# A change to a kernel

A Trainium2 kernel in raw Bass. Each change is traced through the code before it is run; then its result is given, and at the end why.

## The inputs

From the reference program:

~~~python
D_MODEL = 2048
BATCH = 1
SEQ = 256
DEPTH = 1
CHUNK = 64
ROPE_THETA = 10000.0
NORM_EPS = 1e-6
NEG_INF = -1e30
SWA_WINDOW = 128
SWA_WIN_CHUNKS = SWA_WINDOW // CHUNK
SWA_HEADS = 16
SWA_KV_HEADS = 4
SWA_HEAD_DIM = 64
SWA_WIDTH = SWA_HEADS * SWA_HEAD_DIM
MLA_HEADS = 8
MLA_Q_RANK = 512
MLA_KV_RANK = 512
MLA_NOPE_DIM = 128
MLA_ROPE_DIM = 64
MLA_V_DIM = 128
MLA_QK_DIM = MLA_NOPE_DIM + MLA_ROPE_DIM
MLA_WIDTH = MLA_HEADS * MLA_V_DIM
Q_BLOCK = 128
MIX_WIDTH = SWA_WIDTH + MLA_WIDTH
IN_SIZES = (SWA_WIDTH, SWA_KV_HEADS * SWA_HEAD_DIM, SWA_KV_HEADS * SWA_HEAD_DIM,
            MLA_Q_RANK, MLA_KV_RANK, MLA_ROPE_DIM)
IN_COLS = 1024 + 256 + 256 + 512 + 512 + 64
D_FF = 5632
MAX_OFFSET_CHUNKS = 1024
kernel_name = "hybrid_swa_sink_mla_macaron_layer"
_drawn_inputs = setup_inputs
def setup_inputs(seed: int = 0) -> dict:
    key = jax.random.key(seed)
    ks = jax.random.split(key, 32)
    f32 = jnp.float32
    def w(k, shape, fan_in):
        return jax.random.normal(k, shape, f32) * (fan_in ** -0.5)
    def gain(k, n):
        return 1.0 + 0.05 * jax.random.normal(k, (DEPTH, n), f32)
    x = jax.random.normal(ks[0], (BATCH, SEQ, D_MODEL), f32)
    offsets = jax.random.randint(ks[1], (BATCH, 1), 0, MAX_OFFSET_CHUNKS, dtype=jnp.int32) * CHUNK
    positions = (offsets + jnp.arange(SEQ, dtype=jnp.int32)[None, :]).astype(jnp.int32)
    return {
        "x": x,
        "positions": positions,
        "g_pre_ffn1": gain(ks[2], D_MODEL),
        "w_gate1": w(ks[3], (DEPTH, D_MODEL, D_FF), D_MODEL),
        "w_up1": w(ks[4], (DEPTH, D_MODEL, D_FF), D_MODEL),
        "w_down1": w(ks[5], (DEPTH, D_FF, D_MODEL), D_FF),
        "g_post_ffn1": gain(ks[6], D_MODEL),
        "g_pre_mix": gain(ks[7], D_MODEL),
        "w_in": w(ks[8], (DEPTH, D_MODEL, IN_COLS), D_MODEL),
        "attn_sinks": 0.5 * jax.random.normal(ks[9], (DEPTH, SWA_HEADS), f32),
        "g_q_a": gain(ks[10], MLA_Q_RANK),
        "w_q_b": w(ks[11], (DEPTH, MLA_Q_RANK, MLA_HEADS * MLA_QK_DIM), MLA_Q_RANK),
        "g_kv_a": gain(ks[12], MLA_KV_RANK),
        "w_kv_b": w(ks[13], (DEPTH, MLA_KV_RANK, MLA_HEADS * (MLA_NOPE_DIM + MLA_V_DIM)), MLA_KV_RANK),
        "g_out_a": gain(ks[14], SWA_WIDTH),
        "g_out_b": gain(ks[15], MLA_WIDTH),
        "w_out": w(ks[16], (DEPTH, MIX_WIDTH, D_MODEL), MIX_WIDTH),
        "g_post_mix": gain(ks[17], D_MODEL),
        "g_pre_ffn2": gain(ks[18], D_MODEL),
        "w_gate2": w(ks[19], (DEPTH, D_MODEL, D_FF), D_MODEL),
        "w_up2": w(ks[20], (DEPTH, D_MODEL, D_FF), D_MODEL),
        "w_down2": w(ks[21], (DEPTH, D_FF, D_MODEL), D_FF),
        "g_post_ffn2": gain(ks[22], D_MODEL),
        "g_final": gain(ks[23], D_MODEL),
    }
def setup_inputs(seed=0):
    import zlib
    import numpy as np
    out = dict(_drawn_inputs(seed))
    spreads = {}
    factors = {'attn_sinks': 8.0, 'g_post_ffn2': 3.582}
    for name, (base, spread) in spreads.items():
        noise = np.random.default_rng([zlib.crc32(name.encode()), seed]).standard_normal(out[name].shape)
        drawn = base * np.exp(spread * noise) if base else spread * noise
        out[name] = __import__('jax').numpy.asarray(drawn.astype(out[name].dtype))
    for name, factor in factors.items():
        out[name] = (out[name] * factor).astype(out[name].dtype)
    return out
~~~

## The kernel

This version passes the check below. Parts that the changes do not touch are left out, as marked.

~~~python
from contextlib import ExitStack
import numpy as np
import concourse.bass as bass
from concourse import mybir
F32 = mybir.dt.float32
F32R = mybir.dt.float32r
BF16 = mybir.dt.bfloat16
I32 = mybir.dt.int32
ALU = mybir.AluOpType
ACT = mybir.ActivationFunctionType
AX = mybir.AxisListType
P = 128
D = 2048
TOK = 256
NT = TOK // P
FF = 5632
CHUNK = 64
EPS = 1e-6
NEG = -1e30
COLS = 512
KT = 2
SLOTS = 4
KD = D // P
# ... lines 24 to 26 left out
FCH = FF // COLS
DN_UNITS = KF // KT
DCH = D // COLS
QH, KVH, HD = 16, 4, 64
GRP = QH // KVH
MH, NOPE, ROPE_D, VD = 8, 128, 64, 128
# ... lines 33 to 45 left out
GAIN_ROWS = _n
# ... lines 47 to 49 left out
MIX = {}
def _mix_chunks():
    m = 0
    names = ["q0", "q1", "kv", "kr", "cq", "ckv", "qb0", "qb1", "qb2", "kvb0", "kvb1", "kvb2", "kvb3",
             "oa0", "oa1", "oa2", "oa3", "ob0", "ob1", "ob2", "ob3"]
# ... lines 55 to 61 stand in the diff
GROUPS = [
    ("qa0", 18, 20), ("qa1", 18, 20), ("qa2", 25, 27), ("qa3", 25, 27), ("ka0", 32, 34), ("ka1", 32, 34),
    ("kr", 35, 36), ("s0", 37, 38), ("cq0", 38, 39), ("s1", 39, 40), ("o0", 39, 40), ("cq1", 40, 41),
    ("s2", 41, 42), ("o1", 41, 42), ("s3", 43, 44), ("o2", 43, 44), ("s4", 45, 46), ("o3", 45, 46),
# ... lines 66 to 72 left out
CUT_GROUPS = [n for n, _, _ in GROUPS if n[:2] in ("cq", "ck", "oa", "ob")]
STEPS = [("swa", s // NT, s % NT) for s in range(KVH * NT)]
# ... lines 75 to 78 left out
def step_shape(s):
    kind, _, t = STEPS[s]
    return (2, 2 * P) if kind == "mla" and t == 1 else (4, P)
PRE = D // P // 2
HID = COLS // P // 2
# ... lines 84 to 88 left out
GROUP = {n: G_MIX + i for i, (n, _, _) in enumerate(GROUPS)}
# ... lines 90 to 94 left out
CUT = {n: C_MIX + i for i, n in enumerate(CUT_GROUPS)}
ACT_MOVES = {"q0": 11, "q1": 19, "kv": 27, "kr": 28, "qb0": 46, "qb1": 48, "qb2": 50, "kvb0": 52,
             "kvb1": 54, "kvb2": 56, "kvb3": 58, "oa0": 62, "oa1": 66, "oa2": 70, "oa3": 74}
ACT_MOVED = {n: i + 1 for i, n in enumerate(ACT_MOVES)}
# ... lines 99 to 106 stand in the diff
    bodies = [("up_first", 1, GU_UNITS, 1), ("up", 1, GU_UNITS, FCH - 1), ("down_first", 1, DN_UNITS, 1),
              ("down", 1, DN_UNITS, DCH - 1), ("mix", 1, MIX_UNITS, 1)]
    bodies += [(n, 2, u, k) for n, _, u, k in bodies[:4]]
    plan, unit, uses, last, slot = {}, 0, [0] * SLOTS, [None] * SLOTS, 0
    for name, layer, length, times in bodies:
        slots = [(slot + j) % SLOTS for j in range(length)]
        plan[name, layer] = body = dict(n0=unit, length=length, slots=slots, uses=list(uses),
                                        per=[slots.count(s) for s in range(SLOTS)])
        for _ in range(times):
# ... lines 116 to 125 left out
def build(nc, x, positions, gains, g_post_ffn1, g_post_mix, g_post_ffn2, g_final, w_gate1, w_up1,
          w_down1, w_gate2, w_up2, w_down2, w_in, w_q_b, w_kv_b, w_out, attn_sinks, inv_freq, out):
    ctx = ExitStack()
    with ctx:
        def sb(name, shape, dt=F32):
            return ctx.enter_context(nc.sbuf_tensor(name, shape, dt))
        def overlay(region, *groups):
            made, widest = {}, 0
            for group in groups:
# ... lines 135 to 137 left out
                widest = max(widest, sum(int(np.prod(s[1:])) * (2 if d == BF16 else 4) for _, s, d in group))
            sb(region, [P, widest // 4])
            return made
        def sem(name):
            return ctx.enter_context(nc.semaphore(name))
        h = sb("h", [P, NT, D])
        w_raw = sb("w_raw", [P, SLOTS, KT * COLS])
        w_hi = sb("w_hi", [P, SLOTS, KT * COLS], F32R)
        w_lo = sb("w_lo", [P, SLOTS, KT * COLS], F32R)
        y = sb("y", [P, NT, D])
        glu = sb("glu", [P, 2, COLS])
        ident = sb("ident", [P, P])
        gain = sb("gain", [P, GAIN_ROWS])
        stat = sb("stat", [P, 108])
        newton = sb("newton", [P, 12])
# ... lines 153 to 158 left out
        two = overlay("region_x", [("xT_hi", [P, KD, TOK], F32R), ("xT_lo", [P, KD, TOK], F32R)],
                      [("post_gain", [P, D], F32), ("v_mla", [P, NT, MH, VD], F32), ("final_gain", [P, D], F32)])
        xT_hi, xT_lo, post_gain, v_mla, final_gain = (
            two[k] for k in ("xT_hi", "xT_lo", "post_gain", "v_mla", "final_gain"))
        one = overlay(
            "region_h",
            [("hT_hi", [P, KF, TOK], F32R), ("hT_lo", [P, KF, TOK], F32R)],
            [("latent", [P, 2, NT, RANK], F32), ("cT_hi", [P, 8, TOK], F32R), ("cT_lo", [P, 8, TOK], F32R),
# ... lines 167 to 169 left out
             ("qnT", [P, MH, TOK], F32), ("qrT", [P, MH // 2, TOK], F32), ("knT", [P, MH, TOK], F32),
# ... lines 171 to 174 left out
        kaT, v_shift, kr, kr_dup, krT, q_rope, qnT, qrT = (
            one[k] for k in ("kaT", "v_shift", "kr", "kr_dup", "krT", "q_rope", "qnT", "qrT"))
        knT, out_b, pT, rope_tmp, early, late_a, late_b = (
            one[k] for k in ("knT", "out_b", "pT", "rope_tmp", "early", "late_a", "late_b"))
        flat = lambda a: a[:].rearrange("p a b -> p (a b)")
        gain_rows = y[0:GAIN_ROWS, 1, D - P:D]
        turn = y[:, 0, 0:512].rearrange("p (i t n) -> p i t n", i=8, t=NT)
        q_raw, q_rot = y[:, :, 0:1024], y[:, :, 1024:2048]
        qb = y[:, :, 0:MH * QKD]
        kn = flat(qaT).rearrange("p (t h n) -> p t h n", t=NT, h=MH)
        out_a = flat(knT).rearrange("p (t n) -> p t n", t=NT)
        mix_gain = latent[:].rearrange("p a t n -> p (a t n)")
        square_a = out_b
        square_b = flat(qnT).rearrange("p (t n) -> p t n", t=NT)
        bank = ctx.enter_context(nc.psum_tensor("bank", [P, 8, 512], F32))
        SSQ_Y, SSQ_H, RS_Y, RS_H = 0, 8, 10, 12
        SSQ_C, RS_C = 14, 18
        SSQ_A, RS_A, SSQ_B, RS_B = 22, 24, 26, 28
        MX, NM, DS, SUM_Y = 32, 36, 40, 44
# ... lines 194 to 201 stand in the diff
        silu_done, glu_done = sem("silu_done"), sem("glu_done")
        group_done, group_hi, group_moved = sem("group_done"), sem("group_hi"), sem("group_moved")
        y_whole, y_squared, y_moved, h_ready, h_squared = (
            sem(n) for n in ("y_whole", "y_squared", "y_moved", "h_ready", "h_squared"))
        rms_ready, dve_step, pool_step = sem("rms_ready"), sem("dve_step"), sem("pool_step")
# ... lines 207 to 214 stand in the diff
        up0 = {layer: plan["up_first", layer]["n0"] for layer in (1, 2)}
        down0 = {layer: plan["down_first", layer]["n0"] for layer in (1, 2)}
        pre_group = {"h1": G_PRE1, "hm": G_PREM, "h2": G_PRE2}
        pre_cut = {"h1": C_PRE1, "hm": C_PREM, "h2": C_PRE2}
        h_count = {"hm": 0, "h2": 4, "hf": 8}
        h_squares = {"h1": 1, "hm": 2, "h2": 3, "hf": 4}
# ... lines 221 to 223 left out
        def columns(w, k0, col):
            return w[k0 * P:(k0 + KT) * P, bass.ds(col, COLS)].rearrange("(k p) n -> p k n", p=P)
        def mix_source(name, u):
# ... lines 227 to 229 left out
            at = {"q0": COL_Q, "q1": COL_Q + COLS, "kv": COL_KV, "cq": COL_CQ, "ckv": COL_CKV}
            if name in at:
                return columns(w_in, KT * u, at[name])
            if name[:2] == "qb":
                return columns(w_q_b, KT * u, COLS * j)
            if name[:3] == "kvb":
                return columns(w_kv_b, KT * u, COLS * j)
            return columns(w_out, KT * u + (8 if name[:2] == "ob" else 0), COLS * j)
        block = ctx.enter_context(nc.Block())
        @block.sync
        def _(sp):
            def load(b, j, source, c=0):
                s, back = b["slots"][j], b["back"][j]
                if back is not None:
# ... lines 244 to 260 stand in the diff
                        sp.dma_start(pos_i[:], positions.rearrange("(t p) -> p t", p=P)).then_inc(rope_loaded, 16)
                    sp.dma_start(freq[:], inv_freq.partition_broadcast(P)).then_inc(rope_loaded, 16)
                    sp.dma_start(sinks[:], attn_sinks.partition_broadcast(P)).then_inc(sinks_loaded, 16)
                with sp.Fori(0, FCH - 1) as c:
                    load_gate_up(plan["up", layer], COLS * c + COLS, c)
                for j in range(DN_UNITS):
                    load(plan["down_first", layer], j, columns(w_down, KT * j, 0))
                    if j == 4:
                        sp.wait_ge(units_used, down0[layer])
                        post = g_post_ffn1 if layer == 1 else g_post_ffn2
                        sp.dma_start(post_gain[:], post.partition_broadcast(P)).then_inc(post_loaded, 16)
                        if layer == 2:
                            sp.dma_start(final_gain[:], g_final.partition_broadcast(P)).then_inc(final_loaded, 16)
                with sp.Fori(0, DCH - 1) as c:
                    for j in range(DN_UNITS):
                        load(plan["down", layer], j, columns(w_down, KT * j, COLS * c + COLS), c)
                if layer == 2:
                    break
                for name, chunk in MIX.items():
                    for u in range(chunk["units"]):
                        m = chunk["first"] + u
                        load(plan["mix", 1], m, mix_source(name, u))
                        if m == 34:
                            sp.wait_ge(act_moved, ACT_MOVED["kv"])
                            sp.dma_start(v_shift[0:CHUNK, :], kav[CHUNK:P, 0, 256:512]).then_inc(v_shifted, 16)
                            sp.dma_start(v_shift[CHUNK:P, :], kav[0:CHUNK, 1, 256:512]).then_inc(v_shifted, 16)
                        if m == 72:
# ... lines 288 to 297 stand in the diff
                s, back = b["slots"][j], b["back"][j]
                act.wait_ge(raw_loaded[s], 16 * b["per"][s] * c + 16 * (b["uses"][s] + j // SLOTS + 1))
                if back is not None:
                    act.wait_ge(units_used, b["length"] * c + b["n0"] + j - back + 1)
                nc.scalar.activation(w_hi[:, s, :], w_raw[:, s, :], ACT.Copy).then_inc(hi_ready, 1)
            def group_to_hi(g, dst, g0):
                act.wait_ge(group_done, g + 1)
                for k in range(2):
                    last = nc.scalar.activation(dst[:, k, :], bank[:, group_bank(g), TOK * k:TOK * (k + 1)],
                                                ACT.Copy, scale=gain[:, g0 + k:g0 + k + 1])
                last.then_inc(group_hi, 1)
            def h_to_xT_hi(what, g):
# ... lines 310 to 316 stand in the diff
                    last = nc.scalar.activation(y[:, t, :], h[:, t, :], ACT.Square,
                                                accum_out=stat[:, SSQ_H + t:SSQ_H + t + 1])
                last.then_inc(h_squared, 1)
            def silu(layer, c):
                act.wait_ge(units_used, GU_UNITS * c + up0[layer] + UP_UNITS)
                for t in range(NT):
                    last = nc.scalar.activation(glu[:, t, :], bank[:, t, :], ACT.Silu,
                                                scale=stat[:, RS_H + t:RS_H + t + 1])
                last.then_inc(silu_done, 1)
            def hidden_hi(layer, c):
                for g in range(HID):
                    act.wait_ge(group_done, HID * c + hid_group[layer] + g + 1)
                    src = bank[:, group_bank(hid_group[layer] + g), :].rearrange("p (k t) -> p k t", k=2)
                    nc.scalar.activation(hT_hi[:, bass.ds(4 * c + 2 * g, 2), :], src, ACT.Copy).then_inc(group_hi, 1)
            def square_y(layer, c):
                for t in range(NT):
                    if t == 0:
                        act.wait_ge(y_whole, c + DCH * (layer - 1) + 1)
                    else:
                        act.wait_ge(units_used, DN_UNITS * c + down0[layer] + DN_UNITS)
                    nc.scalar.activation(glu[:, t, :], bank[:, t, :], ACT.Square,
                                         accum_out=stat[:, bass.ds(SSQ_Y + 4 * t + c, 1)]).then_inc(y_squared, 1)
            def square_mix(i):
                act.wait_ge(dve_moved, DVE_MOVED[f"ob{i}"])
                for t in range(NT):
                    last = nc.scalar.activation(pT[:, t, :], glu[:, t, :], ACT.Square,
                                                accum_out=stat[:, SSQ_Y + 4 * t + i:SSQ_Y + 4 * t + i + 1])
                last.then_inc(y_squared, NT)
            def ffn(layer, before_it):
# ... lines 346 to 354 stand in the diff
                    if j == 11:
                        act.wait_ge(rms_ready, RMS[f"h{layer}"])
                        silu(layer, 0)
# ... lines 358 to 366 left out
                for j in range(DN_UNITS):
# ... lines 368 to 370 left out
                    if j == 10 and layer == 1:
                        act.wait_ge(turns_ready, 1)
                        nc.scalar.activation(sin[:], turn[:, 6], ACT.Sin, scale=TWO_PI)
                        nc.scalar.activation(cos[:], turn[:, 7], ACT.Sin, scale=TWO_PI).then_inc(table_ready, 1)
                b = plan["down", layer]
                with act.Fori(0, DCH - 1) as c:
# ... lines 377 to 384 left out
            def move(name, pieces, rs, need):
                act.wait_ge(units_used, mix0 + MIX[name]["last"] + 1)
                act.wait_ge(rms_ready, RMS[need])
                for t in range(NT):
                    for dst, col, n in pieces(t):
                        last = nc.scalar.activation(dst, bank[:, MIX[name]["pair"] + t, col:col + n], ACT.Copy,
                                                    scale=stat[:, rs + t:rs + t + 1])
                last.then_inc(act_moved, 1)
            def exps(s):
                kind, _, _ = STEPS[s]
                heads, keys = step_shape(s)
                act.wait_ge(max_ready, s + 1)
                if s >= 2:
                    act.wait_ge(group_done, GROUP[f"s{s - 2}"] + 1)
                for i in range(heads):
                    at = keys * (i // 2)
                    last = nc.scalar.activation(glu[:, s % 2, keys * i:keys * (i + 1)], bank[:, 6 + i % 2, at:at + keys],
                                                ACT.Exp, scale=SWA_SCALE if kind == "swa" else MLA_SCALE,
                                                bias=stat[:, NM + i:NM + i + 1],
                                                accum_out=stat[:, SUM + 4 * (s % 4) + i:SUM + 4 * (s % 4) + i + 1])
# ... lines 405 to 417 stand in the diff
                for name, after in ACT_MOVES.items():
                    if after != j:
                        continue
                    i = int(name[-1]) if name[-1].isdigit() else 0
                    if name in ("q0", "q1"):
                        move(name, lambda t: [(q_raw[:, t, COLS * i:COLS * (i + 1)], 0, COLS)], RS_H, "hm")
                    elif name == "kv":
                        move(name, lambda t: [(kav[:, t, :], 0, COLS)], RS_H, "hm")
                    elif name == "kr":
                        move(name, lambda t: [(kr[:, t, :], 0, ROPE_D)], RS_H, "hm")
                    elif name[:2] == "qb":
                        move(name, lambda t: [(qb[:, t, COLS * i:COLS * (i + 1)], 0, COLS)], RS_C, "c")
                    elif name[:3] == "kvb":
                        if i == 0:
                            act.wait_ge(scores_done, N_SWA)
                        move(name, lambda t: [(kn[:, t, 2 * i + e, :], 2 * P * e, P) for e in range(2)]
                             + [(v_mla[:, t, 2 * i + e, :], 2 * P * e + P, P) for e in range(2)], RS_C + 2, "c")
                    else:
                        if i == 0:
                            act.wait_ge(group_done, GROUP["qr1"] + 1)
                        move(name, lambda t: [(y[:, t, COLS * i:COLS * (i + 1)], 0, COLS)], RS_A, "a")
                if j in (37, 44):
                    i = int(j == 44)
                    act.wait_ge(dve_moved, i + 1)
                    for t in range(NT):
                        col = SSQ_C + 2 * i + t
                        last = nc.scalar.activation(square_a[:, t, 0:RANK], latent[:, i, t, :], ACT.Square,
                                                    accum_out=stat[:, col:col + 1])
                    last.then_inc(latent_squared, 1)
                for name, _, after in GROUPS:
# ... lines 448 to 460 left out
                if j == 55:
                    act.wait_ge(group_moved, GROUP[f"o{N_SWA - 1}"] + 1)
                    for t in range(NT):
                        last = nc.scalar.activation(square_a[:, t, :], out_a[:, t, :], ACT.Square,
                                                    accum_out=stat[:, SSQ_A + t:SSQ_A + t + 1])
                    last.then_inc(o_squared, 1)
                if j == 74:
                    act.wait_ge(group_moved, GROUP[f"o{len(STEPS) - 1}"] + 1)
                    act.wait_ge(scores_done, len(STEPS))
                    for t in range(NT):
                        last = nc.scalar.activation(square_b[:, t, :], out_b[:, t, :], ACT.Square,
                                                    accum_out=stat[:, SSQ_B + t:SSQ_B + t + 1])
                    last.then_inc(o_squared, 1)
                for i in range(3):
                    if j == DVE_MOVES[f"ob{i}"]:
# ... lines 476 to 482 stand in the diff
            def link(ins):
                steps[0] += 1
                ins.then_inc(dve_step, 1)
                dve.wait_ge(dve_step, steps[0])
            def cut_lo(b, j, c=0):
                s = b["slots"][j]
                dve.wait_ge(hi_ready, b["length"] * c + b["n0"] + j + 1)
                nc.vector.tensor_tensor(w_lo[:, s, :], w_raw[:, s, :], w_hi[:, s, :].bitcast(F32),
                                        ALU.subtract).then_inc(lo_ready, 1)
            def group_to_lo(g, cut, lo, hi, g0):
                dve.wait_ge(group_hi, cut + 1)
                for k in range(2):
                    last = nc.vector.scalar_tensor_tensor(
                        out=lo[:, k, :], in0=bank[:, group_bank(g), TOK * k:TOK * (k + 1)],
                        scalar=gain[:, g0 + k:g0 + k + 1], in1=hi[:, k, :].bitcast(F32),
                        op0=ALU.mult, op1=ALU.subtract)
                last.then_inc(group_moved, 1)
            def h_to_xT_lo(what, g):
                ks = slice(2 * g, 2 * g + 2)
# ... lines 502 to 518 stand in the diff
            def glu_product(layer, c):
                dve.wait_ge(units_used, GU_UNITS * c + up0[layer] + GU_UNITS)
                dve.wait_ge(silu_done, c + FCH * (layer - 1) + 1)
                for t in range(NT):
                    last = nc.vector.scalar_tensor_tensor(
                        out=glu[:, t, :], in0=bank[:, 2 + t, :], scalar=stat[:, RS_H + t:RS_H + t + 1],
                        in1=glu[:, t, :], op0=ALU.mult, op1=ALU.mult)
# ... lines 526 to 533 left out
            def y_times_gain(layer, c):
                dve.wait_ge(post_loaded, 16 if layer == 1 else 48)
                cols = bass.ds(COLS * c, COLS)
                for t in range(NT):
                    dve.wait_ge(y_squared, NT * c + 2 * NT * DCH * (layer - 1) + t + 1)
                    nc.vector.tensor_tensor(y[:, t, cols], bank[:, t, :], post_gain[:, cols],
                                            ALU.mult).then_inc(y_moved, 1)
            def step_of_h(what):
                squares, factor = {"hm": (NT * DCH, 0.5), "h2": (2 * NT * DCH, 1.0), "hf": (3 * NT * DCH, 0.5)}[what]
                dve.wait_ge(y_squared, squares)
                rows = stat[:, SSQ_Y:SSQ_Y + NT * DCH].rearrange("p (t c) -> p t c", t=NT)
                link(nc.vector.tensor_reduce(stat[:, SUM_Y:SUM_Y + NT], rows, AX.X, ALU.add))
                inverse_rms(SUM_Y, RS_Y, NT, D, factor)
                dve.wait_ge(rms_ready, RMS[{"hm": "y1", "h2": "ym", "hf": "y2"}[what]])
            def update_h(q):
                cols = slice(COLS * q, COLS * (q + 1))
                for t in range(NT):
                    last = nc.vector.scalar_tensor_tensor(
                        out=h[:, t, cols], in0=y[:, t, cols], scalar=stat[:, RS_Y + t:RS_Y + t + 1],
                        in1=h[:, t, cols], op0=ALU.mult, op1=ALU.add)
                last.then_inc(h_ready, 1)
            def move_mix(i):
                dve.wait_ge(units_used, mix0 + MIX[f"ob{i}"]["last"] + 1)
                dve.wait_ge(rms_ready, RMS["b"])
                dve.wait_ge(act_moved, ACT_MOVED[f"oa{i}"])
                if i:
                    dve.wait_ge(y_squared, NT * (DCH + i))
                cols = slice(COLS * i, COLS * (i + 1))
                for t in range(NT):
                    last = nc.vector.scalar_tensor_tensor(
                        out=glu[:, t, :], in0=bank[:, MIX[f"ob{i}"]["pair"] + t, :],
                        scalar=stat[:, RS_B + t:RS_B + t + 1], in1=y[:, t, cols], op0=ALU.mult, op1=ALU.add)
# ... lines 566 to 568 left out
                for t in range(NT):
                    last = nc.vector.tensor_tensor(y[:, t, cols], glu[:, t, :], mix_gain[:, cols], ALU.mult)
                link(last)
            def ffn(layer, before_it):
# ... lines 573 to 581 stand in the diff
                    if j == 8:
                        rms_of_h(f"h{layer}")
                b = plan["up", layer]
                with dve.Fori(0, FCH - 1) as c:
# ... lines 586 to 599 left out
                with dve.Fori(0, DCH - 1) as c:
                    for j in range(DN_UNITS):
                        cut_lo(b, j, c)
                        if j == 0:
                            y_times_gain(layer, c)
# ... lines 605 to 608 left out
            def before_ffn2():
                move_mix(3)
                step_of_h("h2")
            def row_max(s):
                kind, g, _ = STEPS[s]
                heads, keys = step_shape(s)
                dve.wait_ge(scores_done, s + 1)
                if s:
                    dve.wait_ge(exp_done, s)
                scores = bank[:, 6:8, 0:keys * heads // 2].rearrange("p e (i n) -> p e i n", n=keys)
                mx = stat[:, MX:MX + heads].rearrange("p (i e) -> p e i", e=2)
                link(nc.vector.tensor_reduce(mx, scores, AX.X, ALU.max))
                mx = stat[:, MX:MX + heads]
                if kind == "swa":
                    sink = sinks[:, GRP * g:GRP * (g + 1)]
                    link(nc.vector.scalar_tensor_tensor(out=mx, in0=mx, scalar=SWA_SCALE, in1=sink,
                                                        op0=ALU.mult, op1=ALU.max))
                    nc.vector.tensor_tensor(stat[:, DS:DS + GRP], sink, mx, ALU.subtract)
                    nc.vector.tensor_scalar(stat[:, NM:NM + heads], mx, -1.0, None, ALU.mult).then_inc(max_ready, 1)
                else:
                    nc.vector.tensor_scalar(stat[:, NM:NM + heads], mx, -MLA_SCALE, None, ALU.mult).then_inc(max_ready, 1)
            def move_probabilities(s):
                kind, _, _ = STEPS[s]
                heads, _ = step_shape(s)
# ... lines 633 to 636 left out
                total = stat[:, SUM + 4 * (s % 4):SUM + 4 * (s % 4) + heads]
                dve.wait_ge(exp_done, s + 1)
                rd = stat[:, RD + 4 * (s % 4):RD + 4 * (s % 4) + heads]
                if kind == "swa":
                    link(nc.vector.tensor_tensor(rd, total, stat[:, ESK + 4 * (s % 4):ESK + 4 * (s % 4) + GRP], ALU.add))
# ... lines 642 to 644 left out
            def move_output(s):
                kind, a, t = STEPS[s]
                heads, _ = step_shape(s)
                width = HD if kind == "swa" else VD
                g = GROUP[f"o{s}"]
                dve.wait_ge(group_done, g + 1)
                src = bank[:, group_bank(g), 0:heads * width].rearrange("p (i n) -> p i n", n=width)
                rd = stat[:, RD + 4 * (s % 4):RD + 4 * (s % 4) + heads].unsqueeze(2).broadcast_to([P, heads, width])
                at = (GRP * HD if kind == "swa" else VD) * a
                dst = (out_a if kind == "swa" else out_b)[:, t, at:at + heads * width]
                nc.vector.tensor_tensor(dst.rearrange("p (i n) -> p i n", n=width), src, rd, ALU.mult).then_inc(group_moved, 1)
            def move_group(name):
                g = GROUP[name]
                i = int(name[-1]) if name[-1].isdigit() else 0
                if name in CUT:
# ... lines 660 to 663 left out
                    ks = slice(k0 + 2 * i, k0 + 2 * i + 2)
# ... lines 665 to 670 left out
                if name == "kn0":
                    dve.wait_ge(o_squared, 1)
                dst = {"qa": qaT, "ka": kaT, "qn": qnT, "qr": qrT, "kn": knT}[name[:2]]
                nc.vector.tensor_copy(dst[:, 2 * i:2 * i + 2, :].rearrange("p k t -> p (k t)"),
                                      bank[:, group_bank(g), :]).then_inc(group_moved, 1)
            ffn(1, before_ffn1)
            b = plan["mix", 1]
# ... lines 678 to 690 stand in the diff
                    i = int(j == DVE_MOVES["ckv"])
                    name = ("cq", "ckv")[i]
                    dve.wait_ge(units_used, mix0 + MIX[name]["last"] + 1)
                    for t in range(NT):
                        last = nc.vector.tensor_scalar(latent[:, i, t, :], bank[:, MIX[name]["pair"] + t, :],
                                                       stat[:, RS_H + t:RS_H + t + 1], None, ALU.mult)
                    last.then_inc(dve_moved, 1)
                if j == 45:
                    dve.wait_ge(latent_squared, 2)
                    inverse_rms(SSQ_C, RS_C, 2 * NT, RANK)
                if j == 57:
                    dve.wait_ge(o_squared, 1)
                    inverse_rms(SSQ_A, RS_A, NT, QH * HD)
                if j == 75:
                    dve.wait_ge(o_squared, 2)
                    inverse_rms(SSQ_B, RS_B, NT, MH * VD)
                for name, _, after in GROUPS:
# ... lines 708 to 719 left out
                        move_mix(i)
            ffn(2, before_ffn2)
            y_times_gain(2, DCH - 1)
            dve.wait_ge(y_moved, 2 * NT * DCH)
# ... lines 724 to 735 stand in the diff
            def link(ins):
                steps[0] += 1
                ins.then_inc(pool_step, 1)
                pool.wait_ge(pool_step, steps[0])
# ... lines 740 to 742 left out
            pool.wait_ge(rope_loaded, 32)
            pool.wait_ge(h_squared, 1)
            link(nc.gpsimd.tensor_copy(pos_f[:], pos_i[:]))
            angle, high, low, product, near, total = (turn[:, i] for i in range(6))
            for t in range(NT):
                link(nc.gpsimd.tensor_scalar(angle[:, t, :], freq[:], pos_f[:, t:t + 1], None, ALU.mult))
            link(nc.gpsimd.tensor_scalar(product, angle, 4097.0, None, ALU.mult))
# ... lines 750 to 752 left out
            def wrap(value, unit):
                link(nc.gpsimd.tensor_scalar(near, value, 1.5 * 2.0 ** 23 * unit, None, ALU.add))
# ... lines 755 to 757 left out
            for half in (high, low):
                for piece in INV_TWO_PI:
                    link(nc.gpsimd.tensor_scalar(product, half, piece, None, ALU.mult))
                    wrap(product, 4096.0)
                    wrap(product, 1.0)
                    link(nc.gpsimd.tensor_tensor(total, total, product, ALU.add))
                    wrap(total, 1.0)
            link(nc.gpsimd.tensor_copy(turn[:, 6], total))
            link(nc.gpsimd.tensor_scalar(total, total, 0.25, None, ALU.add))
# ... lines 767 to 775 left out
            def rotate(src, dst, t, heads):
# ... lines 777 to 779 left out
                nc.gpsimd.tensor_tensor(dst[:, :, 0:HALF], x1, c, ALU.mult)
                link(nc.gpsimd.tensor_tensor(tmp, x2, s, ALU.mult))
                link(nc.gpsimd.tensor_tensor(dst[:, :, 0:HALF], dst[:, :, 0:HALF], tmp, ALU.subtract))
                nc.gpsimd.tensor_tensor(dst[:, :, HALF:HD], x2, c, ALU.mult)
                link(nc.gpsimd.tensor_tensor(tmp, x1, s, ALU.mult))
                return nc.gpsimd.tensor_tensor(dst[:, :, HALF:HD], dst[:, :, HALF:HD], tmp, ALU.add)
            heads_of = lambda a, n: a.rearrange("p (h n) -> p h n", n=n)
            pool.wait_ge(table_ready, 1)
            for i in range(2):
                pool.wait_ge(act_moved, ACT_MOVED[f"q{i}"])
                for t in range(NT):
                    cols = slice(COLS * i, COLS * (i + 1))
                    last = rotate(heads_of(q_raw[:, t, cols], HD), heads_of(q_rot[:, t, cols], HD), t, 8)
# ... lines 793 to 807 left out
            for t in range(NT):
                src = heads_of(qb[:, t, :], QKD)[:, :, NOPE:QKD]
                last = rotate(src, q_rope[:, t, :, :], t, MH)
# ... lines 811 to 816 stand in the diff
                s = b["slots"][j]
                pe.wait_ge(lo_ready, b["length"] * c + b["n0"] + j + 1)
                tiles = KT * COLS // width
                for t in range(NT):
                    if free:
                        pe.wait_ge(free[0], free[1] + t)
                    for k in range(tiles):
                        tok = slice(t * P, (t + 1) * P)
                        a_hi, a_lo = hi[:, k0 + k, tok], lo[:, k0 + k, tok]
                        b_hi, b_lo = (w[:, s, k * width:(k + 1) * width] for w in (w_hi, w_lo))
                        acc = bank[:, pair + t, 0:width]
                        nc.tensor.matmul(acc, a_hi, b_hi, start=first and k == 0, stop=False)
# ... lines 829 to 833 left out
            def transposes(g, source, c=0, per=0, blocks=4):
                if per or g >= 2:
                    pe.wait_ge(group_moved, per * c + g - 1)
                for n in range(blocks):
                    last = nc.tensor.transpose(bank[:, group_bank(g), P * n:P * (n + 1)], source(n // 2, n % 2), ident[:])
# ... lines 839 to 845 stand in the diff
            def hidden_groups(layer, c):
                pe.wait_ge(glu_done, c + FCH * (layer - 1) + 1)
                for g in range(HID):
# ... lines 849 to 855 stand in the diff
            def ffn(layer):
                b = plan["up_first", layer]
                for j in range(GU_UNITS):
                    before_unit(f"h{layer}", j)
                    k = j % UP_UNITS
                    unit(b, j, xT_hi, xT_lo, KT * k, k == 0, k == UP_UNITS - 1, pair=2 * (j // UP_UNITS))
                b = plan["up", layer]
                with pe.Fori(0, FCH - 1) as c:
                    pe.wait_ge(silu_done, c + FCH * (layer - 1) + 1)
                    for j in range(GU_UNITS):
# ... lines 866 to 868 left out
                        unit(b, j, xT_hi, xT_lo, KT * k, k == 0, k == UP_UNITS - 1, pair=2 * (j // UP_UNITS), c=c)
# ... lines 870 to 878 left out
                with pe.Fori(0, DCH - 1) as c:
                    for j in range(DN_UNITS):
                        unit(b, j, hT_hi, hT_lo, KT * j, j == 0, j == DN_UNITS - 1, c=c, whole=y_whole,
                             free=(y_moved, NT * c + NT * DCH * (layer - 1) + 1) if j == 0 else None)
            def scores(s):
                kind, a, t = STEPS[s]
                heads, keys = step_shape(s)
                if s:
                    pe.wait_ge(exp_done, s)
                masked = kind == "mla" or t == 0
                if masked:
                    late = late_b[:] if keys == 2 * P else late_a[:].rearrange("p i n -> p (i n)")
                    for e in range(2):
                        rows = slice(HD * e, HD * (e + 1))
                        nc.tensor.matmul(bank[:, 6 + e, 0:keys * heads // 2], early[rows, :], late[rows, :],
                                         start=True, stop=False, skip_group_check=True)
                for i in range(heads):
                    e, n = i % 2, keys * (i // 2)
                    rows, acc, hd = slice(HD * e, HD * (e + 1)), bank[:, 6 + e, n:n + keys], a * (GRP if kind == "swa" else 1) + i
                    if kind == "mla":
                        q = slice(t * P, (t + 1) * P)
                        nc.tensor.matmul(acc, qnT[:, hd, q], knT[:, hd, 0:keys], start=False, stop=False, skip_group_check=True)
                        last = nc.tensor.matmul(acc, qrT[rows, hd // 2, q], krT[rows, 0:keys], start=False, stop=True, skip_group_check=True)
                    elif t == 0:
                        last = nc.tensor.matmul(acc, qaT[rows, hd // 2, 0:P], kaT[rows, a, 0:P], start=False, stop=True, skip_group_check=True)
# ... lines 904 to 909 left out
                last.then_inc(scores_done, 1)
# ... lines 911 to 933 left out
            def mix_group(name):
# ... lines 935 to 964 left out
                elif kind == "s":
                    s = int(name[1:])
                    pe.wait_ge(exp_done, s + 1)
# ... lines 968 to 970 left out
            def mixer():
# ... lines 972 to 975 left out
                for name, chunk in MIX.items():
                    for u in range(chunk["units"]):
# ... lines 978 to 992 left out
                        if u == 0 and chunk["number"] >= 2:
                            pe.wait_ge(*moved[names[chunk["number"] - 2]])
# ... lines 995 to 1008 left out
                        unit(b, m, hi, lo, k0, u == 0, u == chunk["units"] - 1, pair=chunk["pair"],
                             width=ROPE_D if name == "kr" else COLS)
            pe.wait_ge(ident_ready, 1)
            pe.wait_ge(gains_loaded, 16 * len(gains))
            nc.tensor.transpose(bank[:, 7, 0:GAIN_ROWS], gain_rows, ident[0:GAIN_ROWS, 0:GAIN_ROWS]).then_inc(gain_turned, 1)
# ... lines 1014 to 1035 left out
    build(nc, gains=[(ap[g], n) for g, n in GAINS], inv_freq=inv_freq, out=out, **{n: ap[n] for n in names})
    r = run_bass_kernel_spmd(nc, [arrays], core_ids=[0])
    return r.results[0]["out"].reshape(1, TOK, D)
~~~

## The check

Each version is built for the chip and then run in the instruction-level simulator with its race detector on. The run must end, and the outputs must be finite and agree with the reference within bounds. A version can fail by a data race, a semaphore race, a deadlock, NaN or inf, wrong values, a read of memory that it has not written, or a refusal by the build. The simulator fills memory that was never written with NaN and refuses most reads of bytes that still belong to an earlier tile.

## Change 1, to the kernel above

~~~diff
--- before.py
+++ after.py
@@ -55,7 +55,7 @@
     for i, name in enumerate(names):
         units = 1 if name == "kr" else (RANK // P // KT if name[:2] in ("qb", "kv") and name[-1].isdigit()
                                         else 4 if name[:2] in ("oa", "ob") else UP_UNITS)
-        MIX[name] = dict(first=m, units=units, last=m + units - 1, pair=2 * (i % 2), number=i)
+        MIX[name] = dict(first=m, units=units, last=m + units - 1, pair=2 * ((i + 1) % 2), number=i)
         m += units
     return m
 MIX_UNITS = _mix_chunks()
@@ -99,8 +99,10 @@
 DVE_MOVES = {"cq": 36, "ckv": 43, "ob0": 78, "ob1": 82, "ob2": 86}
 DVE_MOVED = {"cq": 1, "ckv": 2, "ob0": 3, "ob1": 4, "ob2": 5, "ob3": 6}
 RMS = {n: i + 1 for i, n in enumerate(["h1", "y1", "hm", "c", "a", "b", "ym", "h2", "y2", "hf"])}
-H_GROUPS_AT = {0: (0, 1), 1: (2, 3), 3: (4, 5), 5: (6, 7)}
-H_MOVED_AFTER = {2: (0, 1), 3: (2, 3), 4: (4, 5), 5: (6,), 6: (7,)}
+H_GROUPS_AT = {"h1": {0: (0, 1), 1: (2,), 2: (3,), 3: (4,), 4: (5,), 5: (6,), 6: (7,)},
+               "hm": {0: (0, 1), 1: (2, 3), 3: (4, 5), 5: (6, 7)}}
+H_MOVED_AFTER = {"h1": {j: (j,) for j in range(8)}, "hm": {2: (0, 1), 3: (2, 3), 4: (4, 5), 5: (6,), 6: (7,)}}
+H_GROUPS_AT["h2"], H_MOVED_AFTER["h2"] = H_GROUPS_AT["hm"], H_MOVED_AFTER["hm"]
 PRE_GAIN = {"h1": "g_pre_ffn1", "hm": "g_pre_mix", "h2": "g_pre_ffn2"}
 ROPED = {"q0": 1, "q1": 2, "ka": 3, "kr": 4, "qb": 5}
 def plan_ring():
@@ -194,8 +196,8 @@
         SUM, ESK, RD = 60, 76, 92
         raw_loaded = [sem(f"raw_loaded{s}") for s in range(SLOTS)]
         hi_ready, lo_ready, units_used = sem("hi_ready"), sem("lo_ready"), sem("units_used")
-        x_loaded, gains_loaded, rope_loaded, sinks_loaded = (
-            sem(n) for n in ("x_loaded", "gains_loaded", "rope_loaded", "sinks_loaded"))
+        x_loaded = [sem(f"x_loaded{q}") for q in range(4)]
+        gains_loaded, rope_loaded, sinks_loaded = (sem(n) for n in ("gains_loaded", "rope_loaded", "sinks_loaded"))
         post_loaded, final_loaded, v_shifted, stored = (
             sem(n) for n in ("post_loaded", "final_loaded", "v_shifted", "stored"))
         ident_ready, gain_turned, gain_ready = (sem(n) for n in ("ident_ready", "gain_turned", "gain_ready"))
@@ -207,8 +209,9 @@
         turns_ready, table_ready, masks_ready, roped = (
             sem(n) for n in ("turns_ready", "table_ready", "masks_ready", "roped"))
         act_moved, dve_moved, latent_squared = sem("act_moved"), sem("dve_moved"), sem("latent_squared")
-        scores_done, max_ready, exp_done, o_squared, out_ready = (
-            sem(n) for n in ("scores_done", "max_ready", "exp_done", "o_squared", "out_ready"))
+        out_ready = [sem(f"out_ready{t}") for t in range(NT)]
+        scores_done, max_ready, exp_done, o_squared, h_gained = (
+            sem(n) for n in ("scores_done", "max_ready", "exp_done", "o_squared", "h_gained"))
         plan = plan_ring()
         weights = {1: (w_gate1, w_up1, w_down1), 2: (w_gate2, w_up2, w_down2)}
         mix0 = plan["mix", 1]["n0"]
@@ -244,17 +247,17 @@
                     sp.wait_ge(lo_ready, b["length"] * c + b["n0"] + j - back + 1)
                 dst = w_raw[:, s, :].rearrange("p (k n) -> p k n", n=source.shape[2])
                 sp.dma_start(dst, source).then_inc(raw_loaded[s], 16)
-            for t in range(NT):
-                sp.dma_start(h[:, t, :], x[t * P:(t + 1) * P, :]).then_inc(x_loaded, 16)
-            row = 0
-            for g, n in gains:
-                sp.dma_start(gain_rows[row:row + n, :], g.rearrange("(k p) -> k p", p=P)).then_inc(gains_loaded, 16)
-                row += n
+            def load_x(q):
+                cols = slice(COLS * q, COLS * (q + 1))
+                sp.dma_start(h[:, :, cols], x[:, cols].rearrange("(t p) n -> p t n", p=P)).then_inc(x_loaded[q], 16)
+            load_x(0)
             for layer in (1, 2):
                 w_gate, w_up, w_down = weights[layer]
                 def load_gate_up(b, col, c=0):
                     for j in range(GU_UNITS):
                         load(b, j, columns(w_gate if j < UP_UNITS else w_up, KT * (j % UP_UNITS), col), c)
+                        if b["n0"] == 0 and j < 3:
+                            load_x(j + 1)
                 load_gate_up(plan["up_first", layer], 0)
                 if layer == 1:
                     with nc.allow_non_contiguous_dma(reason="256 positions"):
@@ -288,10 +291,12 @@
                             sp.wait_ge(group_done, GROUP["ckv1"] + 1)
                             sp.wait_ge(latent_squared, 2)
                             sp.dma_start(mix_gain, g_post_mix.partition_broadcast(P)).then_inc(post_loaded, 16)
-            for t in range(NT):
-                sp.wait_ge(out_ready, t + 1)
-                sp.dma_start(out[t * P:(t + 1) * P, :], y[:, t, :]).then_inc(stored, 16)
-            sp.wait_ge(stored, 16 * NT)
+            for half in range(2):
+                for t in range(NT):
+                    cols = slice(D // 2 * half, D // 2 * (half + 1))
+                    sp.wait_ge(out_ready[t], 2 * half + 2)
+                    sp.dma_start(out[t * P:(t + 1) * P, cols], y[:, t, cols]).then_inc(stored, 16)
+            sp.wait_ge(stored, 16 * 2 * NT)
         @block.scalar
         def _(act):
             def cut_hi(b, j, c=0):
@@ -310,7 +315,8 @@
                 group_to_hi(pre_group[what] + g, xT_hi[:, 2 * g:2 * g + 2, :], GAIN_AT[PRE_GAIN[what]] + 2 * g)
             def square_h(what):
                 if what == "h1":
-                    act.wait_ge(x_loaded, 16 * NT)
+                    for q in range(4):
+                        act.wait_ge(x_loaded[q], 16)
                 else:
                     act.wait_ge(h_ready, h_count[what] + 4)
                 for t in range(NT):
@@ -346,9 +352,9 @@
                 b = plan["up_first", layer]
                 for j in range(GU_UNITS):
                     cut_hi(b, j)
-                    if j == 2:
+                    if j == (0 if layer == 1 else 2):
                         before_it()
-                    for g in H_MOVED_AFTER.get(j, ()):
+                    for g in H_MOVED_AFTER[f"h{layer}"].get(j, ()):
                         h_to_xT_hi(f"h{layer}", g)
                     if j == 7:
                         square_h(f"h{layer}")
@@ -405,13 +411,17 @@
                 if kind == "swa":
                     last = nc.scalar.activation(stat[:, ESK + 4 * (s % 4):ESK + 4 * (s % 4) + GRP], stat[:, DS:DS + GRP], ACT.Exp)
                 last.then_inc(exp_done, 1)
+            row = 0
+            for g, n in gains:
+                act.dma_start(gain_rows[row:row + n, :], g.rearrange("(k p) -> k p", p=P)).then_inc(gains_loaded, 16)
+                row += n
             ffn(1, before_ffn1)
             b = plan["mix", 1]
             for j in range(MIX_UNITS):
                 cut_hi(b, j)
                 if j == 2:
                     square_y(1, DCH - 1)
-                for g in H_MOVED_AFTER.get(j, ()):
+                for g in H_MOVED_AFTER["hm"].get(j, ()):
                     h_to_xT_hi("hm", g)
                 if j == 7:
                     square_h("hm")
@@ -476,7 +486,19 @@
                         square_mix(i)
             ffn(2, before_ffn2)
             square_y(2, DCH - 1)
-            square_h("hf")
+            for q in range(4):
+                act.wait_ge(h_ready, h_count["hf"] + q + 1)
+                for t in range(NT):
+                    cols = slice(COLS * q, COLS * (q + 1))
+                    last = nc.scalar.activation(y[:, t, cols], h[:, t, cols], ACT.Square,
+                                                accum_out=stat[:, SSQ_Y + 4 * t + q:SSQ_Y + 4 * t + q + 1])
+            last.then_inc(h_squared, 1)
+            act.wait_ge(h_gained, 4)
+            act.wait_ge(rms_ready, RMS["hf"])
+            for q in range(4):
+                cols = slice(COLS * q, COLS * (q + 1))
+                nc.scalar.activation(y[:, 1, cols], h[:, 1, cols], ACT.Copy,
+                                     scale=stat[:, RS_H + 1:RS_H + 2]).then_inc(out_ready[1], 1)
         @block.vector
         def _(dve):
             steps = [0]
@@ -502,17 +524,20 @@
                 group_to_lo(pre_group[what] + g, pre_cut[what] + g, xT_lo[:, ks, :], xT_hi[:, ks, :],
                             GAIN_AT[PRE_GAIN[what]] + 2 * g)
             def inverse_rms(ssq, rs, n, width, factor=1.0):
-                v, vh, r, t = (newton[:, 3 * 0:n], newton[:, 4:4 + n], stat[:, rs:rs + n], newton[:, 8:8 + n])
-                link(nc.vector.tensor_scalar(v, stat[:, ssq:ssq + n], 1.0 / width, EPS, ALU.mult, ALU.add))
-                link(nc.vector.tensor_scalar(vh, v, -0.5, None, ALU.mult))
+                v, vh, r, t = newton[:, 0:n], newton[:, 4:4 + n], stat[:, rs:rs + n], newton[:, 8:8 + n]
+                a, e = 1.0 / width / factor ** 2, EPS / factor ** 2
+                nc.vector.tensor_scalar(vh, stat[:, ssq:ssq + n], -0.5 * a, -0.5 * e, ALU.mult, ALU.add)
+                link(nc.vector.tensor_scalar(v, stat[:, ssq:ssq + n], a, e, ALU.mult, ALU.add))
                 link(nc.vector.tensor_scalar(t.bitcast(I32), v.bitcast(I32), 1, None, ALU.logical_shift_right))
                 link(nc.vector.tensor_scalar(r.bitcast(I32), t.bitcast(I32), -1.0, float(0x5F3759DF),
                                              ALU.mult, ALU.add))
-                for _ in range(3):
+                for i in range(3):
                     link(nc.vector.tensor_tensor(t, r, r, ALU.mult))
                     link(nc.vector.tensor_tensor(t, t, vh, ALU.mult))
-                    link(nc.vector.scalar_tensor_tensor(out=r, in0=t, scalar=1.5, in1=r, op0=ALU.add, op1=ALU.mult))
-                nc.vector.tensor_scalar(r, r, factor, None, ALU.mult).then_inc(rms_ready, 1)
+                    last = nc.vector.scalar_tensor_tensor(out=r, in0=t, scalar=1.5, in1=r, op0=ALU.add, op1=ALU.mult)
+                    if i < 2:
+                        link(last)
+                last.then_inc(rms_ready, 1)
             def rms_of_h(what):
                 dve.wait_ge(h_squared, h_squares[what])
                 inverse_rms(SSQ_H, RS_H, NT, D)
@@ -573,9 +598,9 @@
                 b = plan["up_first", layer]
                 for j in range(GU_UNITS):
                     cut_lo(b, j)
-                    if j == 2:
+                    if j == (0 if layer == 1 else 2):
                         before_it()
-                    for g in H_MOVED_AFTER.get(j, ()):
+                    for g in H_MOVED_AFTER[f"h{layer}"].get(j, ()):
                         if layer == 2 and g % 2 == 0:
                             update_h(g // 2)
                         h_to_xT_lo(f"h{layer}", g)
@@ -678,13 +703,15 @@
             for j in range(MIX_UNITS):
                 cut_lo(b, j)
                 if j == 2:
-                    y_times_gain(1, DCH - 1)
-                    dve.wait_ge(y_moved, NT * DCH)
                     step_of_h("hm")
-                for g in H_MOVED_AFTER.get(j, ()):
+                for g in H_MOVED_AFTER["hm"].get(j, ()):
+                    if g == 6:
+                        dve.wait_ge(y_moved, NT * DCH)
                     if g % 2 == 0:
                         update_h(g // 2)
                     h_to_xT_lo("hm", g)
+                    if g == 1:
+                        y_times_gain(1, DCH - 1)
                 if j == 8:
                     rms_of_h("hm")
                 if j in (DVE_MOVES["cq"], DVE_MOVES["ckv"]):
@@ -724,12 +751,16 @@
             step_of_h("hf")
             for q in range(4):
                 update_h(q)
-            rms_of_h("hf")
+            dve.wait_ge(h_squared, h_squares["hf"])
+            rows = stat[:, SSQ_Y:SSQ_Y + NT * 4].rearrange("p (t c) -> p t c", t=NT)
+            link(nc.vector.tensor_reduce(stat[:, SSQ_H:SSQ_H + NT], rows, AX.X, ALU.add))
+            inverse_rms(SSQ_H, RS_H, NT, D)
             dve.wait_ge(rms_ready, RMS["hf"])
             dve.wait_ge(final_loaded, 16)
-            for t in range(NT):
-                nc.vector.scalar_tensor_tensor(out=y[:, t, :], in0=h[:, t, :], scalar=stat[:, RS_H + t:RS_H + t + 1],
-                                               in1=final_gain[:], op0=ALU.mult, op1=ALU.mult).then_inc(out_ready, 1)
+            for q in range(4):
+                cols = slice(COLS * q, COLS * (q + 1))
+                nc.vector.scalar_tensor_tensor(out=y[:, 0, cols], in0=h[:, 0, cols], scalar=stat[:, RS_H:RS_H + 1],
+                                               in1=final_gain[:, cols], op0=ALU.mult, op1=ALU.mult).then_inc(out_ready[0], 1)
         @block.gpsimd
         def _(pool):
             steps = [0]
@@ -811,6 +842,11 @@
                 if t < NT - 1:
                     link(last)
             last.then_inc(roped, 1)
+            pool.wait_ge(final_loaded, 16)
+            for q in range(4):
+                pool.wait_ge(h_ready, h_count["hf"] + q + 1)
+                cols = slice(COLS * q, COLS * (q + 1))
+                nc.gpsimd.tensor_tensor(h[:, 1, cols], h[:, 1, cols], final_gain[:, cols], ALU.mult).then_inc(h_gained, 1)
         @block.tensor
         def _(pe):
             def unit(b, j, hi, lo, k0, first, last_one, pair=0, c=0, width=COLS, whole=None, free=None):
@@ -839,7 +875,7 @@
                 last.then_inc(group_done, 1)
             def h_group(what, g):
                 if what == "h1":
-                    pe.wait_ge(x_loaded, 16 * NT)
+                    pe.wait_ge(x_loaded[g // 2], 16)
                 else:
                     pe.wait_ge(h_ready, h_count[what] + g // 2 + 1)
                 transposes(pre_group[what] + g, lambda i, t: h[:, t, P * (2 * g + i):P * (2 * g + i + 1)])
@@ -849,7 +885,7 @@
                     transposes(hid_group[layer] + g, lambda i, t: glu[:, t, P * (2 * g + i):P * (2 * g + i + 1)],
                                c=c, per=HID)
             def before_unit(what, j):
-                for g in H_GROUPS_AT.get(j, ()):
+                for g in H_GROUPS_AT[what].get(j, ()):
                     h_group(what, g)
                 if j < PRE:
                     pe.wait_ge(group_moved, pre_group[what] + j + 1)
~~~

### Trace

1. The diff, hunk by hunk.
- `_mix_chunks`: `pair` becomes `2 * ((i + 1) % 2)`, so q0 uses banks 2-3, q1 banks 0-1, ob3 banks 2-3.
- `H_GROUPS_AT` and `H_MOVED_AFTER` become tables per norm; the h1 schedule is new.
- Semaphores: `x_loaded` becomes four, `out_ready` two, and `h_gained` is new.
- SP: `x` loads by column quarter, gain loads leave this queue, stores go out in halves.
- ACT: `square_h` waits on four semaphores, `before_it` moves to j == 0 in layer 1, and gain loads start here. The final square runs by quarter, then ACT writes `y[:, 1, ...]`.
- DVE: `inverse_rms` folds in the factor, `y_times_gain(1, 3)` moves after group 1, and the final output covers row tile 0 only.
- Pool: multiplies `h[:, 1, cols]` in place by `final_gain`.
- PE: `x_loaded[g // 2]`, `H_GROUPS_AT[what]`.

2. Bank parity. Chunk 3 of layer 1's last down projection sits in banks 0-1, because its `unit` takes the default pair 0. Does q1 overwrite it before `y_times_gain(1, 3)` has read it? q1 begins at mix unit 8, and `unit` waits `lo_ready` through unit 8. DVE reaches `cut_lo` 8 after the g == 6 step at j == 5, where it does `dve.wait_ge(y_moved, NT * DCH)`, that is 8. The evacuation is finished by then. q0 in banks 2-3 follows the GLU of layer 1, which the down projection consumed. At the far end ob3 is in banks 2-3 and ob2 in 0-1. Layer 2's first gate unit needs h_ready 5, which DVE issues only after `move_mix(3)`. Both ends are ordered.

3. Startup. SP issues x quarter 0, weight unit 0, quarter 1, unit 1, quarter 2, unit 2, quarter 3. Unit 4 is the first that needs a freed slot, so all quarters precede any wait on `lo_ready`. PE does groups 0 and 1 at j = 0 from quarter 0, then waits `group_moved` for 1. ACT at j = 0 cuts, runs `before_it`, then moves group 0; DVE does the same. At j = 1 PE transposes group 2 with `group_moved >= 1`, already met, from `x_loaded[1]`, then waits for 2; ACT and DVE supply group 1 at j = 1. At j = 6 group 7 needs 6, already waited for at j = 5, and unit 7 waits for 8, supplied at j = 7. There is no cycle here. `load_x(j + 1)` runs only where `b["n0"] == 0`, for j = 0, 1, 2, so each `x_loaded[q]` gets one increment of 16.

4. Gain rows. ACT issues the loads into `gain_rows`, a part of `y[:, 1, ...]`; PE waits `16 * len(gains)` before transposing. The ACT square that overwrites `y` comes at j = 7, after the groups whose moves used the turned gains. The bodies of `before_it` are left out, but the issue at the head of ACT's stream depends on no other engine.

5. `inverse_rms`. With factor f, a = 1/(width f²), so the Newton result is f/sqrt(v), and `vh` is -0.5 of the new v. For f = 0.5 the value is 0.5/rms, as before. `vh` is issued before `v` on the same engine, and several linked instructions lie between it and its first read. The last Newton instruction carries `rms_ready`, so the count stays one per call.

6. `post_gain` shares region_x with `xT_hi`. Does moving `y_times_gain(1, 3)` past groups 0 and 1 read clobbered gains? Columns 1536 to 2047 occupy bytes 6144 to 8191 if each overlay group starts at the base (the placing lines are left out). `xT_hi` at 1024 B per k holds groups 0 and 1 in bytes 0 to 4095, and group 3 in 6144 to 8191. Group 3 waits for `h_ready` 2, which `update_h(1)` gives after `y_times_gain`. Group 2 stays within 4096 to 6143. The later read gets intact columns. `update_h(3)` comes at g == 6, after the y_moved wait, so y's last quarter is scaled when read.

7. Final `hf` phase, ACT side. For q = 0 ACT waits `h_ready >= 9`, then squares `h[:, 0, 0:512]` and `h[:, 1, 0:512]` into `y`, accumulating into SSQ_Y columns 0 and 4. DVE reduced the old SSQ_Y values in `step_of_h("hf")` before `update_h(0)`, so that reuse is ordered. `update_h(1)` reads other columns of y than ACT writes.

8. Final phase, Pool side. Does Pool wait until ACT has squared the values it overwrites? The added lines are `pool.wait_ge(final_loaded, 16)`, then per quarter `pool.wait_ge(h_ready, h_count["hf"] + q + 1)`, then a `tensor_tensor` with output `h[:, 1, cols]`. For q = 0 the threshold is 9, the same one ACT waits on. `final_loaded` comes from a DMA in layer 2's down phase and says nothing about ACT's squares. ACT's reads bump `h_squared` only after q = 3, and Pool does not wait on it. For q = 1 both wait for 10; for q = 3 both for 12. The overlap exists in every quarter: ACT reads `h[:, 1, cols]` while Pool writes it.

9. Could another wait close it? `h_gained` runs from Pool to ACT, but ACT's `act.wait_ge(h_gained, 4)` stands after all squares, and orders only the later Copy. Pool's last earlier wait concerns rotation in the mixer. The Trainium skill's architecture page says engines run in parallel and synchronize only through semaphores. The read and the write therefore have no path between them in either direction. If Pool wins, the sum of squares takes gained values as well.

10. Remaining places. The stores wait for `out_ready[t]` 2 and then 4, each fed by one engine in order. DVE writes `y[:, 0, ...]` after `rms_ready`, which follows the squares. The Pool operands are SBUF fp32, legal there.

11. Weighing. Startup, banks and overlay appear ordered, so the run should reach the last phase. There the unordered pair on `h[:, 1, cols]`, Pool's in-place multiply against ACT's Square, holds on every schedule. The forecast is a data race, with wrong values only as its possible consequence.

Verdict before the run: it fails with a data race (chance of passing: 4 in 100).

### Result

The version failed with a data race.

~~~text
RaceCondition: Single-core race (core 0)
WRITE(h) without proper synchronization with prior op READ(h) which is Activation instruction #934, but this WRITE is only synchronized with Activation instructions through #932.
Prior Instruction I-2438 : ACT Activation out=[dt.float32@y_set+2048:[[4096, 128], [1, 512]], dt.float32@stat_set+4:[[108, 128], [1, 1]]] in=[dt.float32@h_set+2048:[[4096, 128], [1, 512]], 0, 1, 0] func=ActivationFunctionType.Square 
Current Instruction I-4360 :  PL TensorTensor wait:S[h_ready]>=9 out=[dt.float32@h_set+2048:[[4096, 128], [1, 512]]] in=[dt.float32@h_set+2048:[[4096, 128], [1, 512]], dt.float32@final_gain_set:[[2048, 128], [1, 512]]] op=AluOpType.mult  update:S[h_gained]++1
~~~

## Why change 1 failed

Another version passed the same check. Against the failing version:

~~~diff
--- before.py
+++ after.py
@@ -188,6 +188,7 @@
         mix_gain = latent[:].rearrange("p a t n -> p (a t n)")
         square_a = out_b
         square_b = flat(qnT).rearrange("p (t n) -> p t n", t=NT)
+        gained = flat(qnT)
         bank = ctx.enter_context(nc.psum_tensor("bank", [P, 8, 512], F32))
         SSQ_Y, SSQ_H, RS_Y, RS_H = 0, 8, 10, 12
         SSQ_C, RS_C = 14, 18
@@ -497,7 +498,7 @@
             act.wait_ge(rms_ready, RMS["hf"])
             for q in range(4):
                 cols = slice(COLS * q, COLS * (q + 1))
-                nc.scalar.activation(y[:, 1, cols], h[:, 1, cols], ACT.Copy,
+                nc.scalar.activation(y[:, 1, cols], gained[:, cols], ACT.Copy,
                                      scale=stat[:, RS_H + 1:RS_H + 2]).then_inc(out_ready[1], 1)
         @block.vector
         def _(dve):
@@ -846,7 +847,8 @@
             for q in range(4):
                 pool.wait_ge(h_ready, h_count["hf"] + q + 1)
                 cols = slice(COLS * q, COLS * (q + 1))
-                nc.gpsimd.tensor_tensor(h[:, 1, cols], h[:, 1, cols], final_gain[:, cols], ALU.mult).then_inc(h_gained, 1)
+                nc.gpsimd.tensor_tensor(gained[:, cols], h[:, 1, cols], final_gain[:, cols],
+                                        ALU.mult).then_inc(h_gained, 1)
         @block.tensor
         def _(pe):
             def unit(b, j, hi, lo, k0, first, last_one, pair=0, c=0, width=COLS, whole=None, free=None):
~~~

Pool multiplies `h[:, 1, cols]` in place while ACT may still be squaring it. Both engines start quarter q on one event. ACT does `act.wait_ge(h_ready, h_count["hf"] + q + 1)` and Pool the same, 8 + 0 + 1 = 9 for the first quarter. ACT's read of row tile 1 (I-2438, `h_set+2048`, accumulating into `stat_set+4`, which is SSQ_Y + 4) and Pool's write of the same 512 columns (I-4360) both sit behind that wait. Nothing then orders one against the other: `final_loaded` is a DMA, `h_squared` is incremented in this phase only after the fourth quarter, and Pool's one printed wait on it, `pool.wait_ge(h_squared, 1)`, stands near the head of its stream and is met by the first square, and `h_gained` runs from Pool to ACT. Hence "only synchronized with Activation instructions through #932", short of #934.

The repair sends the product to `gained = flat(qnT)` and lets ACT's Copy read it, so Pool only reads h. That is a cure. The reused region_h bytes are free by then: h_ready 9 follows `step_of_h("hf")`, which waits `y_squared` 24, after layer 2's last down units.

The first version had no Pool write to h. A chip could be harmed too: the Trainium skill's architecture page calls unsynchronized access to one memory a real hazard, and a gained value read by the Square would corrupt the sum of squares.

The trace in hindsight. The forecast was right. Step 8 decided it, with step 9 closing the other waits: thresholds 9, 10 and 12 recount, and the message names the q = 0 pair.

One remark in step 8 is too broad: Pool does wait on `h_squared`, but only for 1, near the head of its stream, which orders nothing in the last phase.

Step 6 assumed the overlay's base offset, as it said, and step 9's remark on Pool's last earlier wait rests partly on left-out lines. The passing version keeps the startup order, bank parity, the moved `y_times_gain` and the folded factor, so the check settles the first of those doubts in the simulator, and the race message settles the second; on a chip they are not run.

To carry over. When an in-place write moves to another engine, list every other reader of those bytes that starts on the same semaphore value, and look for a wait on that reader's completion, not only on the shared producer.
